# A change to a kernel

A Trainium2 kernel in raw Bass. Each change is traced through the code before it is run; then its result is given, and at the end why.

## The inputs

From the reference program:

~~~python
D_MODEL = 1024
BATCH = 1
SEQ = 1024
DEPTH = 1
HEAD_DIM = 64
D_MIX = D_MODEL
D_ATTN = D_MIX // 2
D_SGU = D_MIX - D_ATTN
N_ATTN_HEADS = D_ATTN // HEAD_DIM
N_SGU_GROUPS = D_SGU // HEAD_DIM
SGU_GROUP_DIM = D_SGU // N_SGU_GROUPS
D_IN_PROJ = 3 * D_ATTN + 2 * D_SGU
DILATED_BRANCHES = ((128, 1), (512, 4), (2048, 16))
SGU_CHUNK = 128
D_FF = 4 * D_MODEL
N_REL_BUCKETS = 32
REL_MAX_DISTANCE = 1024
RMS_EPS = 1e-6
LN_EPS = 1e-5
NEG_INF = -1e30
N_HEADS = 8
N_KV_HEADS = 2
ATTN_WIDTH = N_HEADS * HEAD_DIM
CONV_CH = D_MODEL - ATTN_WIDTH
N_IDX_HEADS = 8
IDX_DIM = 64
TOPK_MAX = 256
CONV_K = 31
D_FF_2 = 4 * D_MODEL
ROPE_THETA = 500000.0
Q_BLOCK = 128
EPS = 1e-6
SPLITS = (ATTN_WIDTH, N_KV_HEADS * HEAD_DIM, N_KV_HEADS * HEAD_DIM,
          N_IDX_HEADS * IDX_DIM, IDX_DIM, N_IDX_HEADS, 2 * CONV_CH)
D_IN = ATTN_WIDTH + 4 * N_KV_HEADS * HEAD_DIM // 2 + N_IDX_HEADS * IDX_DIM + IDX_DIM + N_IDX_HEADS + 2 * CONV_CH
_drawn_inputs = setup_inputs
def setup_inputs(seed=0):
    out = dict(first_inputs(seed))
    for name, value in second_inputs(seed + 1).items():
        if name != "x":
            out[name + "_2"] = value
    return out
def setup_inputs(seed=0):
    import zlib
    import numpy as np
    out = dict(_drawn_inputs(seed))
    spreads = {}
    factors = {'sgu_ln_b': 5.699,
     'b_ada_2': 6.038,
     'g_mix_2': 8.0,
     'conv_b_2': 56.694,
     'conv_norm_g_2': 44.689,
     'conv_norm_b_2': 64.0,
     'g_mlp_2': 8.0,
     'g_final_2': 8.408}
    for name, (base, spread) in spreads.items():
        noise = np.random.default_rng([zlib.crc32(name.encode()), seed]).standard_normal(out[name].shape)
        drawn = base * np.exp(spread * noise) if base else spread * noise
        out[name] = __import__('jax').numpy.asarray(drawn.astype(out[name].dtype))
    for name, factor in factors.items():
        out[name] = (out[name] * factor).astype(out[name].dtype)
    return out
~~~

## The kernel

This version passes the check below. Parts that the changes do not touch are left out, as marked.

~~~python
from contextlib import ExitStack
import numpy as np
import concourse.bass as bass
from concourse import mybir
F32 = mybir.dt.float32
F32R = mybir.dt.float32r
U32 = mybir.dt.uint32
U8 = mybir.dt.uint8
I32 = mybir.dt.int32
ACT = mybir.ActivationFunctionType
ALU = mybir.AluOpType
AX = mybir.AxisListType
P = 128
S = 1024
D = 1024
KT_N = D // P
HALF = 512
NT = S // P
DH = 64
HEADS = 8
ATT = HEADS * DH
# ... lines 22 to 39 left out
IN1, N_IN1 = 0, 20
OUT1 = IN1 + N_IN1
FFN1 = OUT1 + 8
# ... lines 43 to 61 left out
A_RAW = A_SMALL + 2560
A_WHI = A_RAW + 8192
A_WLO = A_WHI + 8192
A_XT = A_WLO + 8192
A_XH = A_XT + 32768
A_XL = A_XH + 32768
A_R = A_XL + 32768
# ... lines 69 to 95 left out
    def __init__(self, sem, n=0):
        self.sem, self.n = sem, n
# ... lines 98 to 104 left out
def build(nc, slabs, ada, xT, vecs, lnrow, sgu_wT, rel_bias, positions, consts, hot, outT, dbg=None):
    ctx = ExitStack()
    def at(name, shape, off, dt=F32):
        return nc.alloc_sbuf_tensor_at(name, shape, dt, offset=off)
    def sem(name):
        return ctx.enter_context(nc.semaphore(name))
    vec = at("vec", [P, N_VEC], A_VEC)
    cst = at("cst", [P, N_CONST], A_CONST)
    ident, swap, ones, flip = (cst[:, n * P:(n + 1) * P] for n in range(4))
# ... lines 114 to 121 left out
    whi = [at(f"whi{b}", [P, KT_N, P], A_WHI + 4096 * b, F32R) for b in range(2)]
    wlo = [at(f"wlo{b}", [P, KT_N, P], A_WLO + 4096 * b, F32R) for b in range(2)]
    XT = at("XT", [P, KT_N, S], A_XT)
    XH = at("XH", [P, KT_N, S], A_XH, F32R)
# ... lines 126 to 136 left out
    QT = at("QT", [P, 4, S], A_R)
    KT = at("KT", [P, 4, S], A_R + 16384)
    NAT = at("NAT", [P, 2, NT, ATT], A_R + 32768)
    TT = [at(f"TT{b}", [P, S], A_XT + 4096 * b) for b in range(2)]
    BIAS = [at(f"BIAS{b}", [P, 1920], A_XT + 8192 + 7680 * b) for b in range(2)]
    TAB = at("TAB", [P, N_TABLE], A_XL + 0)
    HOT = at("HOT", [P, N_TABLE], A_XL + 4 * N_TABLE)
    LNG = at("LNG", [P, 2, ATT], A_XT + 23552)
    SGW = at("SGW", [P, SGU_G, P], A_XT + 27648)
    A_V = A_R + 49152
    VV = at("VV", [P, 2 * NT, ATT], A_V)
    JUNK1 = at("JUNK1", [P, S], A_V + 8 * NT * ATT, mybir.dt.bfloat16)
# ... lines 149 to 156 stand in the diff
    OL = [at(f"OL{b}", [P, S], A_XL + 8192 + 4096 * b) for b in range(2)]
    VONE = [at(f"VONE{b}", [P, 2 * NT, P], A_R + 32768 + 8192 * b) for b in range(2)]
    ATTN = [KT[:, 1, :]] + [QT[:, k, :] for k in range(1, 4)]
    UH = at("UH", [P, KT_N, S], A_R, F32R)
    UL = at("UL", [P, KT_N, S], A_R + 32768, F32R)
    RELU = at("RELU", [P, S], A_R + 65536)
# ... lines 163 to 180 left out
    ANG = [at(f"ANG{b}", [P, S], A_XH + 4096 * b) for b in range(2)]
    TURN, ROUND = at("TURN", [P, S], A_XH + 8192), at("ROUND", [P, S], A_XH + 12288)
    POSI = at("POSI", [P, S], A_XH + 16384, I32)
    M2 = [at(f"M2_{r}", [P, 4, S], A_XH + 16384 * r, F32R) for r in range(2)]
    KS2 = [at(f"KS2_{r}", [P, S], A_COS + 4096 * r, F32R) for r in range(2)]
    KL2 = [at(f"KL2_{r}", [P, S], at_r, F32R) for r, at_r in enumerate((A_COS + 8192, A_XL + 24576))]
# ... lines 187 to 189 left out
    BAND = [at(f"BAND{b}", [P, PHASES * BLOCKS, CB], at_b) for b, at_b in enumerate((A_R + 24576, A_R + 29184, A_R + 33792, A_WHI, A_WLO))]
    VO2 = [at(f"VO2_{r}", [P, NT, P], at_r) for r, at_r in enumerate((A_R + 40960, A_R + 20480))]
# ... lines 192 to 201 left out
    o = A_XT
# ... lines 203 to 213 left out
    assert o <= A_XH
    MASKR = at("MASKR", [P, 3 * P], A_SIG, F32R)
    MK = [at(f"MK{b}", [P, S], at_b, F32R) for b, at_b in enumerate((A_R + 16384, A_SIG))]
    G = [nc.alloc_psum_tensor(f"G{b}", [P, 2, HALF], F32) for b in range(2)]
    TP = [nc.alloc_psum_tensor(f"TP{b}", [P, 2, HALF], F32) for b in range(2)]
    x_spill = nc.dram_tensor("x_spill", [D, S], F32, kind="Internal").ap()
    tab_spill = nc.dram_tensor("tab_spill", [HEADS * N_TABLE], F32, kind="Internal").ap()
# ... lines 221 to 249 left out
    hi_ready, lo_ready = sem("hi_ready"), sem("lo_ready")
    slab_done = sem("slab_done")
# ... lines 252 to 255 left out
    bias_loaded = [sem(f"bias_loaded{b}") for b in range(2)]
    x_hi, x_split = sem("x_hi"), sem("x_split")
    turned_in, turned, turn_out = sem("turned_in"), sem("turned"), sem("turn_out")
    sq_ready, sq_used = sem("sq_ready"), sem("sq_used")
    stat_ready, var_ready, root_ready = sem("stat_ready"), sem("var_ready"), sem("root_ready")
    diag_ready, spread_ready, hf_ready = sem("diag_ready"), sem("spread_ready"), sem("hf_ready")
# ... lines 262 to 268 stand in the diff
    st_ready, st_taken, pt_ready, pt_used = sem("st_ready"), sem("st_taken"), sem("pt_ready"), sem("pt_used")
    sums_out = sem("sums_out")
    inverse_ready, att_scaled = sem("inverse_ready"), sem("att_scaled")
    least_scores, least_taken, shift_ready = sem("least_scores"), sem("least_taken"), sem("shift_ready")
    s2_ready, p2_ready, p2_used = sem("s2_ready"), sem("p2_ready"), sem("p2_used")
    sums2_out, inverse2_ready, att2_scaled = sem("sums2_out"), sem("inverse2_ready"), sem("att2_scaled")
# ... lines 275 to 305 left out
    Gf, TPf = [flat(t) for t in G], [flat(t) for t in TP]
    UNITS2 = [(i, r) for i in range(NT) for r in ((0, 1) if i < NT - 1 else (1, 0))]
    STEPS = [(u, c) for u, (i, r) in enumerate(UNITS2) for c in range(i + 1)]
    last_step = [max(n for n, (v, _) in enumerate(STEPS) if v == u) for u in range(len(UNITS2))]
# ... lines 310 to 340 left out
    def halves(h):
        a, b = slice(0, DH), slice(DH, P)
        return (b, a) if h % 2 else (a, b)
# ... lines 344 to 346 left out
    def near_window(t):
        return min(max(P * t - DH, 0), S - 2 * P)
    def near_keys(back, t):
        return back[:, S - P * (t + 1):S - P * t]
    def far_keys(back, tile):
        c, a = divmod(tile, 2)
        first = S - 1 - c - 4 * (P * a + P - 1)
        return back[:, first:first + 4 * P - 3:4]
    by_class = lambda t: t.rearrange("p (u c) -> p c u", c=4)
    def near_queries(q, t):
        u0 = near_window(t) // 4
        return q.rearrange("p (c u) -> p c u", c=4)[:, :, u0:u0 + DH]
    def guard_out(p):
        return G[p % 2] if p < GUARD_EARLY else TP[0]
    def strip(h, d):
        s_ = STRIP[h % 2][:, 0, :] if d < 4 else STRIP[h % 2][:, 1, :]
        if d < 4:
            offs = [near_window(t) - P * t + P for t in (2 * d, 2 * d + 1)]
            dims = [[offs[1] - offs[0], 2], [1, 4], [4, DH]]
# ... lines 366 to 388 left out
    def _(sp):
# ... lines 390 to 400 left out
        def next_slab(g):
            sp.wait_ge(lo_ready, g - 1)
            load(g, g % 2)
        def load_pairs(first, end):
            with sp.Fori(first, end) as t:
                for j in range(2):
                    sp.wait_ge(lo_ready, t * 2 + (1 + j))
# ... lines 408 to 417 left out
        def to_channels(j, g):
# ... lines 419 to 422 left out
            for at_p in range(PHASES):
                p = PHASES - 1 - at_p
                sp.dma_start(YC[CB * g:CB * (g + 1), j, p * S // PHASES:(p + 1) * S // PHASES],
                             XP[j % 2][CB * at_p:CB * (at_p + 1), g, 0:S // PHASES]).then_inc(conv_out, 16)
# ... lines 427 to 443 left out
    def _(pool):
# ... lines 445 to 449 left out
        pool.dma_start(tab_spill.rearrange("(h n) -> h n", h=HEADS), TAB[0:HEADS, :]).then_inc(tab_stored, 16)
# ... lines 451 to 459 left out
        pool.dma_start(SGW[:, :, :], sgu_wT.rearrange("p (g t) -> p g t", g=SGU_G)).then_inc(sgu_loaded, 16)
        for r in range(2):
            pool.dma_start(LNG[:, r, :], lnrow[r:r + 1, :].broadcast_to([P, ATT])).then_inc(sgu_loaded, 16)
        load_bias(0)
        load_bias(1)
        pool.wait_ge(gated, SGU_G)
# ... lines 466 to 477 stand in the diff
            pool.wait_ge(values_ready, min(h + 3, HEADS))
            if h:
                pool.wait_ge(att_scaled, h)
            pool.tensor_tensor(ATTN[h // 2][own, :], OL[h % 2][own, :], ATTN[h // 2][own, :], ALU.mult).then_inc(att_scaled, 1)
        def head_values(h):
            if h >= 2:
                pool.wait_ge(pt_used, NT * (h - 1))
            if h >= 3:
                pool.wait_ge(att_scaled, h - 2)
            pool.tensor_copy(VONE[h % 2][:, :, h % 2 * DH:(h % 2 + 1) * DH],
                             VV[:, :, h * DH:(h + 1) * DH]).then_inc(values_ready, 1)
        pool.wait_ge(ones_set, 2)
        pool.wait_ge(turned, 20)
        pool.wait_ge(turn_out, 16)
        for b in range(2):
# ... lines 493 to 503 stand in the diff
                load_bias(h + 2)
            if h >= 2:
                head_values(h)
                scale_head(h - 2)
            if 2 <= h + 1 < HEADS:
                pool.wait_ge(st_taken, NT * h)
                load_strips(h + 1)
        scale_head(HEADS - 2)
        scale_head(HEADS - 1)
# ... lines 513 to 531 left out
        with pool.Fori(0, 22) as t:
            for b in range(2):
                pool.wait_ge(ada_loaded[b], t * 16 + 16)
                pool.tensor_tensor(ADA[b][:, :, :], ADA[b][:, :, :],
                                   silc[:, :].unsqueeze(2).broadcast_to([P, KT_N, P]), ALU.mult).then_inc(ada_prod, 1)
                pool.wait_ge(ada_red, t * 2 + (1 + b))
                ada_load(t * 2 + (2 + b), b)
        pool.wait_ge(slab_done, 1 + IN2 - 8)
        pool.dma_start(POSI[:, :], positions.broadcast_to([P, S])).then_inc(pos_loaded, 16)
        for b in range(2):
            pool.wait_ge(ada_loaded[b], 16 * 23)
            pool.tensor_tensor(ADA[b][:, :, :], ADA[b][:, :, :],
                               silc[:, :].unsqueeze(2).broadcast_to([P, KT_N, P]), ALU.mult).then_inc(ada_prod, 1)
            pool.wait_ge(ada_red, 45 + b)
            ada_load(46 + b, b)
        for b in range(2):
            pool.wait_ge(ada_loaded[b], 16 * 24)
            pool.tensor_tensor(ADA[b][:, :, :], ADA[b][:, :, :],
                               silc[:, :].unsqueeze(2).broadcast_to([P, KT_N, P]), ALU.mult).then_inc(ada_prod, 1)
        pool.wait_ge(spilled, 16)
        pool.wait_ge(slab_done, 1 + IN2)
# ... lines 553 to 565 left out
        pool.dma_start(KI[DH:P, :], KI[0:DH, :]).then_inc(ki_doubled, 16)
        for n, i in enumerate(range(TOPK_TILE, NT)):
            pool.wait_ge(idx_added, HEADS * (n + 1))
# ... lines 569 to 571 left out
        pool.wait_ge(idx_scores, HEADS * NQ)
        for r in range(2):
            pool.memset(VO2[r][:, :, DH:P], 1.0).then_inc(ones2_set, 1)
# ... lines 575 to 581 left out
        def scale_unit(u):
            i, r = UNITS2[u]
            pool.wait_ge(inverse2_ready, u + 1)
            for odd in range(2):
                if u or odd:
                    pool.wait_ge(att2_scaled, 2 * u + odd)
                by_head = lambda t: t[0:DH, :].rearrange("p (j q) -> p j q", j=4)[:, odd::2, :]
                own = slice(odd * DH, (odd + 1) * DH)
                pool.tensor_tensor(QT2[own, 2 * r:2 * r + 2, i * P:(i + 1) * P], by_head(OL2[u % 2]), by_head(INV[u % 2]),
# ... lines 591 to 609 left out
    def _(act):
# ... lines 611 to 614 left out
        def hi(g, b, h):
            act.wait_ge(raw_loaded[b], h * 16 + 16)
            if not (isinstance(g, int) and g < 2):
                act.wait_ge(slab_done, g)
            act.activation(whi[b][:, :, :].rearrange("p k n -> p (k n)"), raw[b][:, :], ACT.Copy).then_inc(hi_ready, 1)
        def hi_next(g, b, h):
            hi(g + 1, 1 - b, h + (1 if b else 0))
# ... lines 622 to 638 left out
        hi(0, 0, 0)
        hi(1, 1, 0)
# ... lines 641 to 643 left out
        for q in range(PHASES):
            of_q = slice(CB * q, CB * (q + 1))
            act.activation(eye[of_q, :], ident[of_q, of_q], ACT.Copy).then_inc(eye_ready, 1)
            for g in range(PHASES):
                act.activation(phase_b[of_q, 4 * g:4 * g + 4], vec[CB * g:CB * (g + 1), VCOL["conv_b"]:VCOL["conv_b"] + 4],
                               ACT.Copy).then_inc(eye_ready, 1)
        act.activation(silc[:, :], vec[:, VCOL["c"]:VCOL["c"] + 8], ACT.Silu).then_inc(silc_ready, 1)
        splits(KT_N, 0)
        def to_qk(dst, scale, off):
            def body(m, g, b, h):
                hi_next(g, b, h)
                act.wait_ge(slab_done, g + 2)
                act.activation(dst[:, bass.ds(m + (-off), 1), :].rearrange("p a t -> p (a t)")
                               if not isinstance(m, int) else dst[:, m - off, :],
                               Gf[b], ACT.Copy, scale=scale).then_inc(psum_free[b], 1)
            return body
        def to_tt(func, n0):
            def body(m, g, b, h):
                if isinstance(m, int) and m == n0:
                    hi(g + 2, b, h + 1)
                elif not (isinstance(m, int) and m == n0 + 1):
                    hi_next(g, b, h)
                act.wait_ge(slab_done, g + 2)
# ... lines 667 to 672 left out
        for m in range(4):
            g = IN1 + S_Q1 + m
            hi_next(g, g % 2, g // 2)
            act.wait_ge(slab_done, g + 2)
            act.activation(QT[:, m, :], Gf[g % 2], ACT.Copy, scale=DH ** -0.5).then_inc(psum_free[g % 2], 1)
            if m == 2:
                norm_root()
# ... lines 680 to 693 stand in the diff
            act.activation(QR[m % 2][:, :].rearrange("p (t c) -> p t c", c=P)[:, :, ::-1],
                           QT[:, m, :].rearrange("p (t c) -> p t c", c=P), ACT.Copy, scale=-1.0).then_inc(rounded, 1)
        def operands(h):
            own = halves(h)[0]
            if h < 2:
# ... lines 699 to 707 stand in the diff
                act.wait_ge(row_loaded[h % 2], 64 * (h // 2))
            act.activation(ROW8[h % 2][0:NT, :].rearrange("i (c v) -> i c v", c=4),
                           TP[0][0:NT, 0, 0:P].rearrange("i (v c) -> i c v", c=4), ACT.Copy).then_inc(row_made, 1)
        def sums_copy(h):
            act.wait_ge(pt_used, NT * (h + 1))
            if h >= 2:
                act.wait_ge(att_scaled, h - 1)
            for b in range(2):
                act.activation(OL[h % 2][:, b * HALF:(b + 1) * HALF], TP[1][:, b, :], ACT.Copy).then_inc(sums_out, 1)
        def inverse(h):
            own, other = halves(h)
            act.wait_ge(sums_out, 2 * h + 2)
# ... lines 720 to 725 stand in the diff
            operands(0)
            guard_row(0)
            operands(1)
            round_pair(1)
            for n in range(NT * HEADS):
                h, d = divmod(n, NT)
                if d == 4 and h + 1 < HEADS:
                    guard_row(h + 1)
                act.wait_ge(st_taken, n + 1)
# ... lines 735 to 742 stand in the diff
                    sums_copy(h - 1)
                if d == 3 and h:
# ... lines 745 to 750 stand in the diff
            act.wait_ge(guard_scores, 6 * NT)
            act.wait_ge(att_scaled, 2 * k + 2)
            act.activation(XH[:, k, :], ATTN[k], ACT.Copy).then_inc(x_hi, 1)
        def turned_hi(k0, n, base):
            for k in range(n):
                act.wait_ge(turned, base + k + 1)
                act.activation(XH[:, k0 + k, :], TPf[(base + k) % 2], ACT.Copy).then_inc(x_hi, 1)
        act.wait_ge(slab_done, 1 + OUT1)
# ... lines 759 to 761 left out
        for k in range(2, 4):
            act.wait_ge(st_ready, NT * HEADS)
            attended(k)
        def out_squares(g0, src):
            for m in range(8):
                g = g0 + m
                if m:
                    hi_next(g, g % 2, g // 2)
                    square(m - 1, src, taken(g - 1))
            square(7, src, taken(g))
        out_squares(OUT1, ACC)
        hi_next(FFN1, FFN1 % 2, FFN1 // 2)
# ... lines 774 to 778 left out
        def first_slab(m):
            g = FFN1 + m
            hi(g + 2, g % 2, g // 2 + 1)
            act.wait_ge(slab_done, g + 2)
# ... lines 783 to 787 left out
        def ffn(g0, which):
            def group(grp, last=False):
                for m in range(16):
# ... lines 791 to 793 left out
                    if start and m == (0 if which else 4):
                        hi(g + 2, b, h + 1)
                    elif not (start and m < (2 if which else 6)):
                        hi(grp * 16 + (g + 1), 1 - b, h + (1 if b else 0))
                    if m < 8:
# ... lines 799 to 805 left out
                        else:
                            act.wait_ge(slab_done, grp * 16 + (g + 2))
# ... lines 808 to 810 left out
                        act.activation(UH[:, m, :], (USQ if which else RELU)[:, :], ACT.Copy).then_inc(u_hi, 1)
# ... lines 812 to 819 left out
            if which == 0:
                hi_next(IN2, IN2 % 2, IN2 // 2)
# ... lines 822 to 824 left out
        act.wait_ge(slab_done, 1 + IN2)
# ... lines 826 to 838 left out
        def step(m, func=ACT.Copy, scale=1.0, dst=None, waits=()):
            g = IN2 + m
            if m == 0:
                hi(g + 2, g % 2, g // 2 + 1)
            act.wait_ge(slab_done, g + 2)
# ... lines 844 to 847 left out
            if 0 < m < N_IN2 - 2:
                hi(g + 2, g % 2, g // 2 + 1)
# ... lines 850 to 853 left out
        for i in range(TOPK_TILE, NT):
            for h in range(HEADS):
# ... lines 856 to 858 left out
                act.activation(T2[n % 2][:, 0:P * (i + 1)], Gf[n % 2][:, 0:P * (i + 1)], ACT.Relu,
                               scale=DH ** -0.5).then_inc(idx_relu, 1)
                n += 1
        act.wait_ge(idx_added, HEADS * NQ)
# ... lines 863 to 880 left out
        EARLY = 2 * P
        def query_high(r, cols):
            own = halves(r)[0]
            act.activation(M2[r][own, :, cols], QT2[own, :, cols], ACT.Copy).then_inc(stack_hi, 1)
        count_signs(bits_beside[4])
        for m in range(5, N_IN2):
            if m < S_CONV:
                step(m, dst=T2[m % 2][:, :], scale=-DH ** -0.5 if m < S_K else 1.0, waits=[(roped, m - 1)])
# ... lines 889 to 895 left out
            if m == 12:
                act.wait_ge(roped, 10)
                for r in range(2):
                    for at_p in halves(r):
                        act.activation(KS2[r][at_p, :], KT2[halves(r)[0], :], ACT.Copy).then_inc(stack_hi, 1)
                act.activation(UNIT[:, :], ident, ACT.Copy).then_inc(consts_ready, 1)
                act.activation(MINUS[:, :], ones, ACT.Copy, scale=-1.0).then_inc(consts_ready, 1)
        act.wait_ge(slab_done, 1 + OUT2)
# ... lines 904 to 907 left out
        act.activation(MASKR[:, :], MASK01[:, :], ACT.Copy).then_inc(consts_ready, 1)
# ... lines 909 to 917 left out
        def sums_inverse(u):
# ... lines 919 to 921 left out
            act.activation(OL2[u % 2][:, :], TP[1][:, u % 2, :], ACT.Copy).then_inc(sums2_out, 1)
            act.wait_ge(sums2_out, u + 1)
            act.activation(OL2[u % 2][DH:P, :], OL2[u % 2][DH:P, :], ACT.Ln).then_inc(act_seq, 1)
            aseq.n += 1
            aseq.wait(act)
            act.activation(INV[u % 2][0:DH, :], OL2[u % 2][DH:P, :], ACT.Exp, scale=-1.0).then_inc(inverse2_ready, 1)
        def shift(u):
# ... lines 929 to 933 left out
            for j in range(4):
                act.activation(diagonal(u)[:, j, :], ident, ACT.Copy, scale=least_col[:, 4 * u + j:4 * u + j + 1]).then_inc(shift_ready, 1)
# ... lines 936 to 940 left out
        for n in range(len(STEPS)):
# ... lines 942 to 944 left out
            act.activation(PT2[n % 4][:, :], G[0][:, n % 2, :], ACT.Exp, scale=-1.0).then_inc(p2_ready, 1)
# ... lines 946 to 954 left out
            if n == FIRST_STEP + CONV_STEPS + 2:
                act.wait_ge(conv_used, PE_GROUPS)
                hi(OUT2, OUT2 % 2, OUT2 // 2)
            if n == FIRST_STEP + CONV_STEPS + 3:
                hi(OUT2 + 1, (OUT2 + 1) % 2, (OUT2 + 1) // 2)
# ... lines 960 to 966 left out
        for j in range(4):
# ... lines 968 to 974 left out
            act.activation(XH[:, 4 + j, :].rearrange("p (n q) -> p n q", q=PHASES), in_time(HC[j % 2][:, :]), ACT.Copy).then_inc(x_hi, 1)
        act.wait_ge(att2_scaled, 2 * len(UNITS2))
        for k in range(4):
            act.activation(XH[:, k, :], QT2[:, k, :], ACT.Copy).then_inc(x_hi, 1)
        out_squares(OUT2, XT)
        hi_next(FFN2, FFN2 % 2, FFN2 // 2)
# ... lines 981 to 985 left out
    def _(pe):
        t_sq, t_stat, t_sqr = Tally(sq_used), Tally(stat_ready), Tally(sq_ready)
        t_diag, t_spread = Tally(diag_ready), Tally(spread_ready)
        def product(g, b, h, xh, xl, fresh=None, base=0, before_last=None, order=range(KT_N)):
            pe.wait_ge(lo_ready, g + 1)
            pe.wait_ge(psum_free[b], h + 1)
            for at_k, k in enumerate(order):
                if fresh is not None:
                    pe.wait_ge(fresh, base + at_k + 1)
                if before_last and at_k == KT_N - 1:
                    before_last()
                for n, (w, x) in enumerate(((whi, xh), (whi, xl), (wlo, xh))):
                    for half in range(2):
                        last = pe.matmul(G[b][:, half, :], w[b][:, k, :], x[:, k, half * HALF:(half + 1) * HALF],
# ... lines 1000 to 1006 stand in the diff
                if step < KT_N:
                    pe.wait_ge(fresh, base + step + 1)
                for one, at_k in ((g, step), (g + 1, step - PAIR_LAG)):
# ... lines 1010 to 1015 stand in the diff
                                             start=(at_k == 0 and n == 0), stop=(at_k == KT_N - 1 and n == 2))
                    if at_k == KT_N - 1:
                        last.then_inc(slab_done, 1)
        def fill(n, g):
            pe.wait_ge(lo_ready, g + 1)
            pe.wait_ge(psum_free[g % 2], g // 2 + 1)
            for _ in range(n):
                pe.matmul(G[g % 2][:, 1, :], whi[g % 2][:, 0, :], whi[g % 2][:, 0:4, :], start=True, stop=True)
# ... lines 1024 to 1026 left out
        def columns(src, out, first, last):
            for t in range(NT):
                ins = pe.matmul(out[:, 0, t:t + 1], src[:, t * P:(t + 1) * P], ones[:, 0:1], start=(first and t == 0), stop=last,
# ... lines 1030 to 1042 left out
        def norm_spread(dg):
            t_diag.wait(pe, 1)
            for half in range(2):
                last = pe.matmul(TP[0][:, half, :], ones, dg[:, half * 4:half * 4 + 4, :].rearrange("p t n -> p (t n)"),
# ... lines 1047 to 1055 left out
        for c in range(N_TABLE // HALF):
            last = pe.matmul((G[0], G[1], TP[0])[c // 2][0:HEADS, c % 2, :], RB[0:33, :], HOT[0:33, c * HALF:(c + 1) * HALF],
# ... lines 1058 to 1080 left out
        for m in range(13, 17):
# ... lines 1082 to 1086 left out
            for g in (2 * m - 26, 2 * m - 25):
                if g >= 2:
                    pe.wait_ge(gated, g - 1)
                pe.matmul(TP[g % 2][:, 0, :], SGW[:, g, :], NAT[:, 1, :, g * DH:(g + 1) * DH],
# ... lines 1091 to 1093 left out
        def turn_values(j):
            g = IN1 + S_V1 + j
            pe.wait_ge(psum_free[g % 2], g // 2 + 2)
            for which, keys in ((1, near_keys), (0, far_keys)):
                par = 1 - which
                pe.wait_ge(turn_out, 8 + 2 * j + par - 1)
                for t in range(NT):
                    src = keys(TT[g % 2], t)
# ... lines 1102 to 1117 left out
        def guard(p):
            h, i = divmod(p, NT)
            own = halves(h)[0]
# ... lines 1121 to 1130 left out
            for _ in range(2 if p < NT else 1):
                for half in range(2):
                    last = pe.matmul(guard_out(p)[:, half, :], QR[h // 2 % 2][own, i * P:(i + 1) * P],
                                     KR[h // 2 % 2][own, half * HALF:(half + 1) * HALF], start=True, stop=True)
            last.then_inc(guard_scores, 1)
        def guard_row(h):
            pe.wait_ge(guard_taken, NT * (h + 1))
            pe.matmul(TP[0][0:NT, 0, 0:P], nega[:, NT * (h % 2):NT * (h % 2 + 1)], flip, start=True, stop=True).then_inc(row_ready, 1)
# ... lines 1139 to 1159 stand in the diff
            pe.wait_ge(pt_ready, n + 1)
            if d == 0:
                pe.wait_ge(values_ready, h + 1)
                pe.wait_ge(ones_set, 4)
            if d < 2 and h:
                pe.wait_ge(sums_out, 2 * h - 1 + d)
            for j in range(2):
                p = PT[n % 4][:, j * 2 * P:(j + 1) * 2 * P]
                for b in range(2):
                    if d < 4:
                        t = 2 * d + j
                        u0 = near_window(t) // 4
                        lo_u, hi_u = max(u0, b * P), min(u0 + DH, (b + 1) * P)
                        if lo_u < hi_u:
                            last = pe.matmul(by_class(TP[1][:, b, :])[:, :, lo_u - b * P:hi_u - b * P], VONE[h % 2][:, NT + t, :],
# ... lines 1175 to 1181 left out
        def dilated_attention():
# ... lines 1183 to 1197 left out
            for n in range(NT * HEADS + PV_BEHIND):
                p = n + GUARD_AHEAD
                if n < NT * HEADS:
                    scores_by_key(n)
                if p % NT == 0 and p <= NT * HEADS:
# ... lines 1203 to 1205 left out
                if p < NT * HEADS:
                    guard(p)
        dilated_attention()
        product_pair(OUT1, XH, XL, x_split, 8, order=(4, 5, 6, 7, 0, 1, 2, 3))
        slabs_of(pe, OUT1, 2, 8, x1)
        norm(FFN1, 22)
        def ffn(g0, which, xbase):
            def ada_sum(grp, a):
                pe.wait_ge(ada_red, grp * 12 + (a + 1))
                col = grp * 12 + a
                pe.matmul(TP[1][:, 1, col:col + 1] if isinstance(col, int) else TP[1][:, 1, bass.ds(col, 1)], RED[a % 2][:, :], ones[:, 0:1],
# ... lines 1217 to 1262 left out
        for m in range(5):
# ... lines 1264 to 1270 left out
            if m == 1:
                for t in range(NT):
                    last = pe.transpose(TP[1][:, 0, t * 8:t * 8 + 8], T2[0][DH:DH + 8, t * P:(t + 1) * P],
                                        ident[DH:DH + 8, DH:DH + 8])
# ... lines 1275 to 1280 left out
        for i in range(TOPK_TILE, NT):
            for h in range(HEADS):
                at_p = slice((h % 2) * DH, (h % 2 + 1) * DH)
                if n >= 2:
                    pe.wait_ge(idx_relu, n - 1)
                for c in range(0, i + 1, 4):
                    cw = min(4, i + 1 - c) * P
                    last = pe.matmul(G[n % 2][:, c // 4, 0:cw], QI[at_p, h // 2, i * P:(i + 1) * P],
                                     KI[at_p, c * P:c * P + cw], start=True, stop=True)
# ... lines 1290 to 1335 left out
        def scores_by_key2(n):
            u, c = STEPS[n]
            i, r = UNITS2[u]
            tile, keys = slice(i * P, (i + 1) * P), slice(c * P, (c + 1) * P)
# ... lines 1340 to 1343 left out
            mask = MASKR[:, (i and P) + c * P:(i and P) + (c + 1) * P] if i < TOPK_TILE else MK[i % 2][:, keys]
            out = G[0][:, n % 2, :]
            pe.matmul(out, KS2[r][:, keys], M2[r][:, :, tile], start=True, stop=False)
            pe.matmul(out, KL2[r][:, keys], M2[r][:, :, tile], start=False, stop=False)
            pe.matmul(out, MINUS[:, :], diagonal(u)[:, :, :], start=False, stop=False)
            pe.matmul(out, mask, UNIT[:, :].unsqueeze(1).broadcast_to([P, 4, P]), start=False, stop=True).then_inc(s2_ready, 1)
# ... lines 1350 to 1361 left out
        def conv_means():
# ... lines 1363 to 1365 left out
            for half in range(2):
                for j in range(4):
                    last = pe.matmul(TP[0][:, half, :], ones, YC[:, j, half * HALF:(half + 1) * HALF],
                                     start=(j == 0), stop=(j == 3))
            last.then_inc(conv_mean, 1)
        def sparse_attention():
# ... lines 1372 to 1382 left out
            for n in range(len(STEPS) + PV_BEHIND):
# ... lines 1384 to 1395 left out
                if n == STAT_AT:
                    norm_stat(4, SSQ2, G[1])
# ... lines 1398 to 1406 left out
    def _(dve):
# ... lines 1408 to 1416 left out
        for n, s in enumerate((slab_done, psum_free[0], psum_free[1], usq_ready, mod_col, mod_col)):
            dve.memset(keep[:, n:n + 1], 0).then_inc(s, 1)
        def lo(g, b):
            dve.wait_ge(hi_ready, g + 1)
            dve.tensor_tensor(wlo[b][:, :, :].rearrange("p k n -> p (k n)"), raw[b][:, :],
                              whi[b][:, :, :].bitcast(F32).rearrange("p k n -> p (k n)"), ALU.subtract).then_inc(lo_ready, 1)
# ... lines 1423 to 1436 left out
        def norm(width, eps, tiles=KT_N, sq=SQ, ssq=SSQ, dg=DG, first=0, stat=TP[1], between=None, last_on_pe=False, summed=None):
# ... lines 1438 to 1452 left out
            t_diag.inc(dve.tensor_tensor(dg[:, :, :], ident.unsqueeze(1).broadcast_to([P, NT, P]),
                                         rstd[:, :].unsqueeze(2).broadcast_to([P, NT, P]), ALU.mult))
            t_spread.wait(dve, 1)
        def split_norm(scale, bias, base):
            def low(k):
                dve.wait_ge(x_hi, base + k + 1)
                hi_part = XH[:, k, :].bitcast(F32)
                if bias is None:
                    dve.tensor_tensor(XL[:, k, :], HF[k % 2][:, :], hi_part, ALU.subtract).then_inc(x_split, 1)
                else:
                    dve.scalar_tensor_tensor(out=XL[:, k, :], in0=HF[k % 2][:, :], scalar=bias(k), in1=hi_part,
                                             op0=ALU.add, op1=ALU.subtract).then_inc(x_split, 1)
# ... lines 1465 to 1484 left out
        for b, made in enumerate((Gf[0], Gf[1], TPf[0])):
            last = dve.tensor_scalar(TAB[0:HEADS, b * S:(b + 1) * S], made[0:HEADS, :], -1.0, None, ALU.mult)
        last.then_inc(tab_copied, 1)
        lo(0, 0)
        lo(1, 1)
# ... lines 1490 to 1492 left out
        def only_lo(m, g, b, h):
            lo(g + 1, 1 - b)
# ... lines 1495 to 1499 left out
        def sgu_norm():
# ... lines 1501 to 1508 left out
            for t in range(NT):
                last = dve.tensor_scalar(NAT[:, 1, t, :], NAT[:, 1, t, :], mv3[:, t, 0:1], rstd[:, t:t + 1],
                                         ALU.subtract, ALU.mult)
            seq(last)
        def sgu_affine(r, op):
            last = dve.tensor_tensor(NAT[:, 1, :, :], NAT[:, 1, :, :],
                                     LNG[:, r, :].unsqueeze(1).broadcast_to([P, NT, ATT]), op)
# ... lines 1516 to 1519 left out
        def gate(g):
            dve.wait_ge(mixed_mm, g + 1)
            z = NAT[:, 0, :, g * DH:(g + 1) * DH]
            dve.scalar_tensor_tensor(out=z, in0=TP[g % 2][:, 0, :].rearrange("p (n c) -> p n c", n=NT),
                                     scalar=V("sgu_b", g), in1=z, op0=ALU.add, op1=ALU.mult).then_inc(gated, 1)
        def turned_values(j):
            for which in (1, 0):
# ... lines 1527 to 1533 stand in the diff
            if m == 10:
                sgu_norm()
                dve.wait_ge(sgu_loaded, 48)
            if m == 11:
                sgu_affine(0, ALU.mult)
            if m == 12:
# ... lines 1540 to 1547 left out
        def turned_lo(k0, n, base, xbase, between=None):
            for k in range(n):
# ... lines 1550 to 1553 left out
                dve.tensor_tensor(XL[:, k0 + k, :], TPf[(base + k) % 2], XH[:, k0 + k, :].bitcast(F32),
                                  ALU.subtract).then_inc(x_split, 1)
# ... lines 1556 to 1567 left out
        def biased(n):
# ... lines 1569 to 1571 left out
            dve.wait_ge(st_ready, n + 1)
# ... lines 1573 to 1576 left out
            dve.tensor_tensor(split(PT[n % 4][:, :]), split(G[n % 4 // 2][:, n % 2, :]), strip(h, d), ALU.subtract).then_inc(st_taken, 1)
        def dilated_attention():
            guard(0)
            guard(1)
            turned_lo(4, 4, 16, 8, lambda k: guard(k + 2))
            for p in range(6, GUARD_AHEAD):
                guard(p)
            for n in range(NT * HEADS):
# ... lines 1585 to 1592 stand in the diff
            dve.wait_ge(x_hi, 12 + k + 1)
            if k == 2:
                dve.wait_ge(att_scaled, HEADS)
            dve.tensor_tensor(XL[:, k, :], ATTN[k], XH[:, k, :].bitcast(F32), ALU.subtract).then_inc(x_split, 1)
        for m in range(8):
            g = OUT1 + m
            if m:
                lo(g + 1, (g + 1) % 2)
                add_square(m - 1)
            dve.wait_ge(slab_done, g + 2)
            dve.tensor_copy(ACC[:, m, :], Gf[g % 2]).then_inc(psum_free[g % 2], 1)
        norm(D, RMS_EPS, first=7, between=lambda: lo(FFN1 + 1, (FFN1 + 1) % 2), last_on_pe=True)
        def low_scaled(k):
            dve.wait_ge(x_hi, 16 + k + 1)
            dve.scalar_tensor_tensor(out=XL[:, k, :], in0=XT[:, k, :], scalar=V("g_pre_ffn", k),
                                     in1=XH[:, k, :].bitcast(F32), op0=ALU.mult, op1=ALU.subtract).then_inc(x_split, 1)
# ... lines 1609 to 1612 left out
        for k in range(2, KT_N):
            if k == 4:
                lo(FFN1 + 2, FFN1 % 2)
# ... lines 1616 to 1618 left out
        norm(D, RMS_EPS, first=KT_N, between=lambda: lo(FFN1 + 3, (FFN1 + 1) % 2))
# ... lines 1620 to 1624 left out
        def angles(m):
# ... lines 1626 to 1628 left out
            if m in (9, 12):
                quarter = 0.25 if m == 9 else 0.0
                seq(dve.tensor_scalar(ROUND[:, :], TURN[:, :], float(1 / (2 * np.pi)), quarter, ALU.mult, ALU.add))
                seq(dve.tensor_scalar(ROUND[:, :], ROUND[:, :], MAGIC, MAGIC, ALU.add, ALU.subtract))
# ... lines 1633 to 1642 left out
        def ffn(g0, which, scale):
            def group(grp, first=False, last=False):
                for m in range(16):
                    g, b = g0 + m, (g0 + m) % 2
                    start = isinstance(grp, int) and grp == 0
                    if start and which == 0 and m < 2:
                        lo(g + 4, b)
                    elif start and m == (0 if which else 4):
                        lo(g + 2, b)
                    elif not (start and m < (2 if which else 6)):
                        lo(grp * 16 + (g + 1), 1 - b)
# ... lines 1654 to 1659 left out
                    if m < 8:
# ... lines 1661 to 1666 left out
                        elif which == 0:
                            dve.wait_ge(slab_done, grp * 16 + (g + 2))
# ... lines 1669 to 1680 left out
                        dve.tensor_tensor(UL[:, m, :], (USQ if which else RELU)[:, :], UH[:, m, :].bitcast(F32),
                                          ALU.subtract).then_inc(u_split, 1)
                    else:
                        if last and m > 8:
                            add_square(m - 9, SQF, SSQF)
                        dve.wait_ge(slab_done, grp * 16 + (g + 2))
# ... lines 1687 to 1703 left out
        for r, name in enumerate(("g_mix", "g_mlp")):
# ... lines 1705 to 1707 left out
        norm(D, RMS_EPS, KT_N, SQF, SSQF, DGF, first=7, between=lambda: lo(IN2 + 1, (IN2 + 1) % 2), last_on_pe=True)
# ... lines 1709 to 1727 left out
        for m in range(1, 5):
            lo(IN2 + m + 1, (IN2 + m + 1) % 2)
            rope(m - 1, KI[:, :] if m == 1 else QI[:, m - 2, :])
            if m == 1:
                dve.wait_ge(wi_turned, 1)
                seq(dve.tensor_scalar(wi[:, :], TP[1][:, 0, 0:8 * NT], float(np.float32(HEADS ** -0.5)), None, ALU.mult))
        rope(4, QI[:, 3, :])
        lo(IN2 + 6, (IN2 + 6) % 2)
        n = 0
        for i in range(TOPK_TILE, NT):
            sc = SC[:, score_at(i):score_at(i + 1)]
            for h in range(HEADS):
# ... lines 1740 to 1748 left out
        tiles = [(n, i, SC[:, score_at(i):score_at(i + 1)]) for n, i in enumerate(range(TOPK_TILE, NT))]
        t_bit, t_counted = Tally(cand_ready), Tally(act_counted)
        def count(which, op, level):
            for r, n in enumerate(which):
# ... lines 1753 to 1792 left out
        def select_mask(i):
# ... lines 1794 to 1806 left out
            dve.scalar_tensor_tensor(out=MK[i % 2][:, 0:w], in0=out_of, scalar=BIG, in1=equal, op0=ALU.mult,
                                     op1=ALU.subtract).then_inc(masks_made, 1)
            dve.wait_ge(masks_made, i - TOPK_TILE + 1)
        def key_low(r, cols=slice(0, S)):
            own = halves(r)[0]
            dve.wait_ge(stack_hi, 2 * r + 2)
            if r:
                dve.wait_ge(slab_done, 1 + OUT2)
            for at_p in halves(r):
                dve.tensor_tensor(KL2[r][at_p, cols], KT2[own, cols], KS2[r][own, cols].bitcast(F32), ALU.subtract).then_inc(stack_lo, 1)
        EARLY = 2 * P
        def query_low(r, cols):
            own, other = halves(r)
            dve.wait_ge(stack_hi, 4 + r + (1 if cols.start == 0 else 3))
            dve.tensor_tensor(M2[r][other, :, cols], QT2[own, :, cols], M2[r][own, :, cols].bitcast(F32), ALU.subtract).then_inc(stack_lo, 1)
        def band(n):
# ... lines 1823 to 1826 left out
            if n == PHASES:
                dve.wait_ge(slab_done, 1 + OUT2)
# ... lines 1829 to 1832 left out
            dve.tensor_tensor(band_of(n)[:, :, :], eye[:, :].unsqueeze(1).broadcast_to([P, PHASES * BLOCKS, CB]),
                              WT[j > 0][:, j, g, :].unsqueeze(2).broadcast_to([P, PHASES * BLOCKS, CB]), ALU.mult).then_inc(band_ready, 1)
# ... lines 1835 to 1838 left out
        for m in range(5, 19):
            if m < N_IN2 - 2:
                lo(IN2 + m + 2, (IN2 + m + 2) % 2)
            if 6 <= m <= 10:
                rope(m - 1, QT2[:, m - 6, :] if m < 10 else KT2[:, :])
            if m == 11:
                dve.wait_ge(v2_turned, 1)
                for r in range(2):
                    dve.tensor_copy(VO2[r][:, :, 0:DH], TPf[1].rearrange("p (t c) -> p t c", t=NT)[:, :, r * DH:(r + 1) * DH]).then_inc(v2_ready, 1)
# ... lines 1848 to 1864 left out
        first_cols, rest = slice(0, EARLY), slice(EARLY, S)
# ... lines 1866 to 1904 left out
        for u in range(-MIN_AHEAD, len(UNITS2)):
# ... lines 1906 to 1918 left out
            if u == -2:
                query_low(0, rest)
                band(4)
            if u == -1:
                key_low(1, rest)
                query_low(1, rest)
                band(5)
        for g in (OUT2, OUT2 + 1):
            lo(g, g % 2)
# ... lines 1928 to 1933 left out
        norm(ATT, RMS_EPS, 4, SQ2, SSQ2, DG2, first=4, stat=G[1])
# ... lines 1935 to 1937 left out
        for j in range(4):
            dve.wait_ge(x_hi, 32 + j + 1)
            dve.tensor_tensor(XL[:, 4 + j, :].rearrange("p (n q) -> p n q", q=PHASES), in_time(HC[j % 2][:, :]),
                              XH[:, 4 + j, :].bitcast(F32).rearrange("p (n q) -> p n q", q=PHASES), ALU.subtract).then_inc(x_split, 1)
        dve.wait_ge(att2_scaled, 2 * len(UNITS2))
        dve.wait_ge(p2_used, len(STEPS))
        for k in range(4):
            dve.wait_ge(x_hi, 36 + k + 1)
            dve.tensor_tensor(XL[:, k, :], QT2[:, k, :], XH[:, k, :].bitcast(F32), ALU.subtract).then_inc(x_split, 1)
        dve.wait_ge(x_back, 16)
        for m in range(8):
# ... lines 1949 to 1952 left out
            dve.wait_ge(slab_done, g + 2)
# ... lines 1954 to 1970 left out
def kernel(**inputs):
# ... lines 1972 to 1975 left out
    one, pair = P, DH
# ... lines 1977 to 2024 left out
~~~

## The check

Each version is built for the chip and then run in the instruction-level simulator with its race detector on. The run must end, and the outputs must be finite and agree with the reference within bounds. A version can fail by a data race, a semaphore race, a deadlock, NaN or inf, wrong values, a read of memory that it has not written, or a refusal by the build. The simulator fills memory that was never written with NaN and refuses most reads of bytes that still belong to an earlier tile. The race detector takes semaphore waits and drains, with what follows from them, as order. Queue order serves between TensorE's matmuls and transposes, except in the row-tile case below; on another engine it does not order a compute instruction's write after an earlier compute instruction's read, whatever the distance. It also counts as data races, when nothing orders them, two engines on one PSUM bank and 32-partition quadrant, reads included; two matmuls from different row tiles of one tiling mode into one bank and quadrant; and two Pool instructions in which different Q7 cores both read or both write the same 16 partitions, the cores being counted from each operand's start partition. A wait on an engine's compute instruction covers its earlier compute instructions. Most reads of SBUF or PSUM bytes last written under another tensor's name are refused, padding included.

## Change 1, to the kernel above

~~~diff
--- before.py
+++ after.py
@@ -149,8 +149,10 @@
     assert A_V + 8 * NT * ATT + 2 * S <= nc.sbuf_usable_end
     STRIP = [at(f"STRIP{b}", [P, 2, 384], A_XT + 23552 + 3072 * b) for b in range(2)]
     ROW8 = [at(f"ROW8_{b}", [P, P], A_XT + 29696 + 512 * b) for b in range(2)]
-    KA = [at(f"KA{b}", [P, S], A_XT + 4096 * b) for b in range(2)]
-    QA = [at(f"QA{b}", [P, S], A_XH + 8192 + 4096 * b) for b in range(2)]
+    KH = [at(f"KH{b}", [P, S], A_XT + 4096 * b, F32R) for b in range(2)]
+    QHL = [at(f"QHL{b}", [P, S], A_XH + 8192 + 4096 * b, F32R) for b in range(2)]
+    KLO = [at(f"KLO{b}", [P, S], A_WLO + 4096 * b, F32R) for b in range(2)]
+    QHR = [at(f"QHR{b}", [P, S], A_WHI + 4096 * b, F32R) for b in range(2)]
     QR = [at("QR0", [P, S], A_XH, F32R), at("QR1", [P, S], A_R, F32R)]
     KR = [at("KR0", [P, S], A_XH + 4096, F32R), at("KR1", [P, S], A_R + 16384, F32R)]
     PT = [at(f"PT{b}", [P, HALF], A_XL + 2048 * b) for b in range(4)]
@@ -262,7 +264,7 @@
     strip_loaded = [sem(f"strip_loaded{b}") for b in range(2)]
     row_loaded = [sem(f"row_loaded{b}") for b in range(2)]
     rounded, operands_ready, ones_set = sem("rounded"), sem("operands_ready"), sem("ones_set")
-    zeros_set = sem("zeros_set")
+    zeros_set, lows_ready = sem("zeros_set"), sem("lows_ready")
     values_ready = sem("values_ready")
     guard_scores, guard_taken = sem("guard_scores"), sem("guard_taken")
     row_ready, row_made = sem("row_ready"), sem("row_made")
@@ -466,12 +468,31 @@
         load_strips(0)
         load_strips(1)
         pool.wait_ge(turned, 16)
+        pool.wait_ge(slab_done, 1 + OUT1)
         for b in range(2):
-            pool.memset(KA[b][DH:P, :], 0.0).then_inc(zeros_set, 1)
-            pool.memset(QA[b][DH:P, :], 0.0).then_inc(zeros_set, 1)
+            other = halves(b)[1]
+            one = ones[other, :].unsqueeze(1).broadcast_to([DH, NT, P])
+            for t in (KLO, QHR):
+                pool.tensor_tensor(t[b][other, :].rearrange("p (t c) -> p t c", c=P), one, one, ALU.subtract).then_inc(zeros_set, 1)
         pool.wait_ge(zeros_set, 4)
         for b in range(2):
-            pool.memset(KA[b][DH:DH + 1, :], 1.0).then_inc(ones_set, 1)
+            row = halves(b)[1].start
+            one = ones[row:row + 1, :].unsqueeze(1).broadcast_to([1, NT, P])
+            pool.tensor_tensor(KLO[b][row:row + 1, :].rearrange("p (t c) -> p t c", c=P), one, one, ALU.mult).then_inc(ones_set, 1)
+        def low_parts(h):
+            own, other = halves(h)
+            pool.wait_ge(operands_ready, 4 * (h + 1))
+            pool.tensor_tensor(KLO[h % 2][own, ::-1], KT[own, h // 2, :], KH[h % 2][own, ::-1].bitcast(F32),
+                               ALU.subtract).then_inc(lows_ready, 1)
+            in_class = lambda t: t.rearrange("p (c u) -> p c u", c=4)
+            pool.wait_ge(ones_set, 4)
+            pool.wait_ge(values_ready, max(h, 2))
+            if h > 2:
+                pool.wait_ge(att_scaled, h - 2)
+            pool.wait_ge(lows_ready, 2 * h + 1)
+            pool.tensor_tensor(in_class(QHL[h % 2][other, :]), by_class(QT[own, h // 2, :]),
+                               in_class(QHL[h % 2][own, :].bitcast(F32)), ALU.subtract).then_inc(lows_ready, 1)
+            pool.wait_ge(lows_ready, 2 * h + 2)
         def scale_head(h):
             own = halves(h)[0]
             pool.wait_ge(inverse_ready, h + 1)
@@ -493,11 +514,13 @@
             head_values(b)
             pool.memset(VONE[b][:, :, (1 - b) * DH:(2 - b) * DH], 1.0).then_inc(ones_set, 1)
         for h in range(HEADS):
+            low_parts(h)
             pool.wait_ge(row_made, h + 1)
             if h >= 2:
                 pool.wait_ge(st_ready, NT * (h - 1))
+            row = halves(h)[1].start
             for c in range(4):
-                pool.dma_start(QA[h % 2][DH:DH + 1, c * 2 * P:(c + 1) * 2 * P],
+                pool.dma_start(QHR[h % 2][row:row + 1, c * 2 * P:(c + 1) * 2 * P],
                                ROW8[h % 2][0:NT, c * 32:(c + 1) * 32]).then_inc(row_loaded[h % 2], 16)
             if h + 2 < HEADS:
                 pool.wait_ge(guard_taken, NT * (h + 1))
@@ -680,14 +703,16 @@
         slabs_of(act, IN1, S_K1, S_V1, to_qk(KT, 1.0, S_K1))
         for j in range(4):
             g = IN1 + S_V1 + j
-            hi_next(g, g % 2, g // 2)
+            if j < 3:
+                hi_next(g, g % 2, g // 2)
             act.wait_ge(slab_done, g + 2)
             act.wait_ge(turned, 8 if j < 2 else 8 + 2 * (j - 1))
             act.activation(TT[g % 2][:, ::-1], Gf[g % 2], ACT.Copy).then_inc(psum_free[g % 2], 1)
         def round_pair(m):
             if m == 1:
                 act.wait_ge(rounded, 2)
-                act.wait_ge(operands_ready, 4)
+                act.wait_ge(operands_ready, 8)
+                act.wait_ge(lows_ready, 4)
             if m >= 2:
                 act.wait_ge(guard_scores, 2 * NT * (m - 1))
             act.activation(KR[m % 2][:, :], KT[:, m, :], ACT.Copy).then_inc(rounded, 1)
@@ -699,9 +724,11 @@
                 act.wait_ge(turned, 16)
             else:
                 act.wait_ge(st_ready, NT * (h - 1))
-            act.activation(KA[h % 2][0:DH, ::-1], KT[own, h // 2, :], ACT.Copy).then_inc(operands_ready, 1)
-            act.activation(QA[h % 2][0:DH, :].rearrange("p (c u) -> p c u", c=4), by_class(QT[own, h // 2, :]),
-                           ACT.Copy).then_inc(operands_ready, 1)
+            for at_p in halves(h):
+                act.activation(KH[h % 2][at_p, ::-1], KT[own, h // 2, :], ACT.Copy).then_inc(operands_ready, 1)
+            for q in (QHL, QHR):
+                act.activation(q[h % 2][own, :].rearrange("p (c u) -> p c u", c=4), by_class(QT[own, h // 2, :]),
+                               ACT.Copy).then_inc(operands_ready, 1)
         def guard_row(h):
             act.wait_ge(row_ready, h + 1)
             if h >= 2:
@@ -720,6 +747,8 @@
             act.activation(OL[h % 2][other, :], OL[h % 2][other, :], ACT.Ln).then_inc(act_seq, 1)
             aseq.n += 1
             aseq.wait(act)
+            if h < 2:
+                act.wait_ge(lows_ready, 2 * (h + 3))
             act.activation(ATTN[h // 2][own, :], OL[h % 2][other, :], ACT.Exp, scale=-1.0).then_inc(inverse_ready, 1)
         def dilated_attention():
             act.preload_act_table_set("natural_log_exp_and_others")
@@ -735,8 +764,9 @@
                 act.activation(PT[n % 4][:, :], PT[n % 4][:, :], ACT.Exp).then_inc(pt_ready, 1)
                 if n in (10, 26):
                     round_pair(n // 16 + 2)
-                if n == 40:
-                    hi_next(OUT1, OUT1 % 2, OUT1 // 2)
+                if n == NT * (HEADS - 1) + 1:
+                    act.wait_ge(st_ready, NT * (HEADS - 1))
+                    hi(OUT1, OUT1 % 2, OUT1 // 2)
                 if d == 1 and 1 <= h < HEADS - 1:
                     operands(h + 1)
                 if d == 2 and h:
@@ -745,6 +775,8 @@
                     inverse(h - 1)
                 if n in (52, 60):
                     attended(n // 8 - 6)
+            act.wait_ge(st_ready, NT * HEADS)
+            hi(OUT1 + 1, (OUT1 + 1) % 2, (OUT1 + 1) // 2)
             sums_copy(HEADS - 1)
             inverse(HEADS - 1)
         def attended(k):
@@ -1000,7 +1032,7 @@
                                          start=(at_k == 0 and n == 0), stop=(at_k == KT_N - 1 and n == 2))
             last.then_inc(slab_done, 1)
         def product_pair(g, xh, xl, fresh, base, order=range(KT_N)):
-            pe.wait_ge(lo_ready, g + 2)
+            pe.wait_ge(lo_ready, g + 1)
             for one in (g, g + 1):
                 pe.wait_ge(psum_free[one % 2], one // 2 + 1)
             for step in range(KT_N + PAIR_LAG):
@@ -1010,6 +1042,8 @@
                     if not 0 <= at_k < KT_N:
                         continue
                     b, k = one % 2, order[at_k]
+                    if (one, at_k) == (g + 1, 0):
+                        pe.wait_ge(lo_ready, g + 2)
                     for n, (w, x) in enumerate(((whi, xh), (whi, xl), (wlo, xh))):
                         for half in range(2):
                             last = pe.matmul(G[b][:, half, :], w[b][:, k, :], x[:, k, half * HALF:(half + 1) * HALF],
@@ -1139,21 +1173,24 @@
         def scores_by_key(n):
             h, d = divmod(n, NT)
             if d == 0:
-                pe.wait_ge(operands_ready, 2 * (h + 1))
+                pe.wait_ge(operands_ready, 4 * (h + 1))
+                pe.wait_ge(lows_ready, 2 * (h + 1))
                 pe.wait_ge(row_loaded[h % 2], 64 * (h // 2 + 1))
                 pe.wait_ge(ones_set, 2)
             if n == 0:
                 pe.wait_ge(guard_taken, GUARD_EARLY)
             if n >= 4:
                 pe.wait_ge(st_taken, n - 3)
-            k, q = KA[h % 2][:, :], QA[h % 2][:, :]
             for j in range(2):
-                if d < 4:
-                    keys, queries = near_keys(k, 2 * d + j), near_queries(q, 2 * d + j)
-                else:
-                    c = d - 4
-                    keys, queries = far_keys(k, 2 * c + j), q[:, c * 2 * P:(c + 1) * 2 * P]
-                last = pe.matmul(G[n % 4 // 2][:, n % 2, j * 2 * P:(j + 1) * 2 * P], keys, queries, start=True, stop=True)
+                for n_part, (k, q) in enumerate(((KH, QHL), (KLO, QHR))):
+                    k, q = k[h % 2][:, :], q[h % 2][:, :]
+                    if d < 4:
+                        keys, queries = near_keys(k, 2 * d + j), near_queries(q, 2 * d + j)
+                    else:
+                        c = d - 4
+                        keys, queries = far_keys(k, 2 * c + j), q[:, c * 2 * P:(c + 1) * 2 * P]
+                    last = pe.matmul(G[n % 4 // 2][:, n % 2, j * 2 * P:(j + 1) * 2 * P], keys, queries,
+                                     start=(n_part == 0), stop=(n_part == 1))
             last.then_inc(st_ready, 1)
         def weighted_values(n):
             h, d = divmod(n, NT)
@@ -1527,7 +1564,7 @@
                 dve.wait_ge(turned, 8 + 2 * j + 2 - which)
                 dve.tensor_copy(VV[:, which * NT:(which + 1) * NT, j * P:(j + 1) * P], TPf[1 - which].rearrange("p (t c) -> p t c", t=NT)).then_inc(turn_out, 1)
         for m in range(20):
-            if m:
+            if 0 < m < N_IN1 - 1:
                 lo(IN1 + m + 1, (m + 1) % 2)
             if 2 <= m < 10:
                 turned_tile(m - 2)
@@ -1585,8 +1622,9 @@
                 biased(n)
                 if n + GUARD_AHEAD < NT * HEADS:
                     guard(n + GUARD_AHEAD)
-                if n == NT * HEADS - 6:
-                    lo(OUT1 + 1, (OUT1 + 1) % 2)
+                if n == NT * HEADS - 5:
+                    lo(OUT1, OUT1 % 2)
+            lo(OUT1 + 1, (OUT1 + 1) % 2)
         dilated_attention()
         dve.wait_ge(pt_used, NT * HEADS)
         for k in range(4):
~~~

### Trace

1. The hunks in order:
   - KA/QA become KH, QHL (same bytes, F32R) plus KLO at `A_WLO` and QHR at `A_WHI`, the slab-weight bytes.
   - New semaphore `lows_ready`.
   - Pool builds zeros and a row of ones by `tensor_tensor`, and gains `low_parts`.
   - Pool calls `low_parts(h)` and sends the row into QHR.
   - ACT skips `hi` of slab 20 at j=3; `round_pair(1)` waits more.
   - `operands` writes four pieces.
   - `inverse` waits on `lows_ready` for h<2.
   - ACT issues `hi(20)` at n=57 and `hi(21)` after the loop.
   - `product_pair` splits its `lo_ready` wait.
   - `scores_by_key` does two accumulating matmuls per j.
   - DVE skips `lo(20)` at m=19, then does it at n=59, and `lo(21)` after the loop.

2. Arithmetic. Even h: own = 0:64, other = 64:128. KH holds rounded K in both halves. QHL holds rounded Q in own and Q minus it in other. KLO holds K minus rounded K in own, and zeros with a row of ones at `other.start`; QHR holds rounded Q in own, and zeros with the guard row there. The sum is Kh·Qh + Kh·Ql + Kl·Qh + row. Odd h swaps the halves, and buffer h%2 keeps the same halves for every head. `KLO[own, ::-1]` subtracts `KH[own, ::-1]`, which is K in forward order, so orders agree. The guard row, rounded to F32R, is one shift per query in near and far steps alike, so it cancels between numerator and sums. The values hold.

3. PSUM. j takes 256 columns of one bank. Part 0 has start=True, part 1 start=False, and j=0 is finished before j=1's start clears the bank's bits. By the Trainium skill's PSUM page the clear leaves data alone. Both parts use all 128 rows, so no row-tile pair arises.

4. Operand legality. Pool `tensor_tensor` reads F32 `ones` in SBUF and writes F32R; none touches PSUM. The row DMA goes from F32 to F32R, which is a cast; the skill's DMA page ties casts to GpSimd issue, and `pool.dma_start` is that. Shapes: 256 elements against [8, 32], as before.

5. Are weight bytes free when QHR and KLO are first written? Slab 19 is the last of IN1. Pool has `pool.wait_ge(slab_done, 1 + OUT1)` = 21: the initial memset gives 1, twenty slabs give 20. ACT's `operands(0)` follows `turned` 16; `turn_values(3)` waits `psum_free` after slab 19 was taken, so all products are past. DVE's `lo(19)` read of whi precedes `lo_ready` 20, which product 19 awaited. With `j < 3` the last early `hi` is 19; with `m < 19` the last early `lo` is 19. Closed.

6. First reads. PE waits `operands_ready` 4(h+1), `lows_ready` 2(h+1), `row_loaded`, `ones_set` 2. Pool waited `zeros_set` 4 before the ones rows, so `ones_set` 2 covers the zeros. KH[both], QHL[own], QHR[own] are four increments per head. Every byte is written under its own name.

7. Rewriting for h>=2. ACT waits `st_ready` 8(h-1), so PE has left head h-2; Pool's `low_parts(h)` waits `operands_ready` 4(h+1), which follows that. Pool's old reads of KH and QHL precede `lows_ready`, which PE awaited. Row DMA keeps its `st_ready` wait.

8. Does anything overwrite K or Q before Pool reads it? QR1 and KR1 lie on QT[:,0] and KT[:,0]; `round_pair(1)` waits `operands_ready` 8 and `lows_ready` 4, covering heads 0 and 1. ATTN[0] is KT[:,1]: `inverse(0)` overwrites head 2's K and waits `lows_ready` 6; `inverse(1)` waits 8, covering head 3. ATTN[1..3] are QT[:,1..3]; `inverse(2)` follows the scores of head 2, whose PE wait includes `lows_ready` 6, and likewise each later head. Closed.

9. Do the new waits close a cycle?
   - Start: ACT `round_pair(1)` needs `low_parts(1)`. Pool iteration 0 needs `row_made` 1 and `guard_taken` 8; ACT's `guard_row(0)` comes earlier on ACT and itself implies `guard_taken` 8. `operands(1)` also precedes.
   - n=11: `inverse(0)` needs `low_parts(2)`, which needs `operands_ready` 12 from n=9, `row_made` 2 from n=4, `guard_taken` 16 and `st_taken` 8. No printed line among these awaits ACT's n=11.
   - n=19: `inverse(1)` needs `low_parts(3)`: `inverse_ready` 1 from n=11, `st_taken` 16, `operands_ready` 16 from n=17, `row_made` 3 from n=12, all earlier on ACT.
   - Last: `low_parts(7)` waits `att_scaled` 5, given by `scale_head(4)` in iteration 6, after `inverse(4)` at n=43; PE's scores 56 follow. `values_ready` 7 comes from `head_values(6)`, also iteration 6.

   GUARD_AHEAD, PV_BEHIND and some bodies of these loops are left out.

10. Pool against itself, with cores counted from operand starts. `low_parts(0)` first piece starts at partition 0, as do the VONE copies and memsets, so cores agree. Its second piece writes 64:128 from start 64: `ones_set` 4, `values_ready` 2 and `lows_ready` 1 are awaited first. `low_parts(1)` begins after `lows_ready` 2. At h=3 the first piece is on 64:128; `head_values(2)` was awaited inside `scale_head(0)` by `values_ready` 3, and `scale_head(0)` is on 0:64. The second piece writes 0:64 after `att_scaled` 1. At h=4, `scale_head(1)` is on 64:128 while the first piece starts at 0. The zero builds for b=0 and b=1 are on disjoint halves; the ones rows wait for 4, and the kept `ones_set` 2 wait precedes the copies.

11. Returning the weight bytes. At n=57 ACT waits `st_ready` 56: heads 0 to 6 are scored, so QHR[0] and KLO[0], last used by head 6, are dead. `hi(20, 0, 10)` waits `raw_loaded[0]` 176, which matches load 20. DVE `lo(20)` at n=59 waits `hi_ready` 21, inheriting `st_ready` 56. `hi(21)` waits `st_ready` 64, and `lo(21)` waits `hi_ready` 22. ACT at n=57 needs only `st_taken` 58, so DVE does not wait on itself. SP's load 21 waits `lo_ready` 20, met early; load 22 waits 21.

12. `product_pair` waits `lo_ready` 21, then 22 before slab 21's first matmul, which reads whi[1]. At OUT2 DVE does both `lo` in order. XH[:,2:4], the bytes of QHL, are rewritten by `attended(2)`, `attended(3)` after `st_ready` 64.

13. Nothing found fails. The riskiest new access is ACT's `inverse(0)` writing over KT[:,1], closed by `act.wait_ge(lows_ready, 2 * (h + 3))`; next is the reuse of the weight bytes, closed by the `st_ready` 56 and 64 waits. What remains is unseen lines, such as any filler matmul on slab 20's weights during attention, and the builder's view of strided F32R operands. The forecast is a pass.

Verdict before the run: it passes the check (chance of passing: 77 in 100).

### Result

The version passed the check.

## Why change 1 passed

A near version read memory that it had not written, or went out of bounds:

~~~text
RuntimeError: Attempt to read data for sbuf tensor KLO0_95 (id: 52) accessed memory that's potentially conflicting with
  - FILL0_99 (line 108, 
~~~

From that version to this one:

~~~diff
--- before.py
+++ after.py
@@ -154,5 +154,4 @@
     KLO = [at(f"KLO{b}", [P, S], A_WLO + 4096 * b, F32R) for b in range(2)]
     QHR = [at(f"QHR{b}", [P, S], A_WHI + 4096 * b, F32R) for b in range(2)]
-    FILL = [at(f"FILL{n}", [P, S], (A_WLO, A_WHI)[n % 2] + 4096 * (n // 2)) for n in range(4)]
     QR = [at("QR0", [P, S], A_XH, F32R), at("QR1", [P, S], A_R, F32R)]
     KR = [at("KR0", [P, S], A_XH + 4096, F32R), at("KR1", [P, S], A_R + 16384, F32R)]
@@ -473,10 +472,12 @@
         for b in range(2):
             other = halves(b)[1]
-            for rest in FILL[2 * b:2 * b + 2]:
-                pool.memset(rest[other, :], 0.0).then_inc(zeros_set, 1)
+            one = ones[other, :].unsqueeze(1).broadcast_to([DH, NT, P])
+            for t in (KLO, QHR):
+                pool.tensor_tensor(t[b][other, :].rearrange("p (t c) -> p t c", c=P), one, one, ALU.subtract).then_inc(zeros_set, 1)
         pool.wait_ge(zeros_set, 4)
         for b in range(2):
             row = halves(b)[1].start
-            pool.memset(FILL[2 * b][row:row + 1, :], 1.0).then_inc(ones_set, 1)
+            one = ones[row:row + 1, :].unsqueeze(1).broadcast_to([1, NT, P])
+            pool.tensor_tensor(KLO[b][row:row + 1, :].rearrange("p (t c) -> p t c", c=P), one, one, ALU.mult).then_inc(ones_set, 1)
         def low_parts(h):
             own, other = halves(h)
~~~

The unused halves of the score operands are where this could most easily break. `scores_by_key` multiplies all 128 partitions of `KLO` and `QHR`, but `low_parts` and `operands` fill only the `own` half of each. The other 64 partitions lie in slab-weight bytes last written as `wlo` and `whi`, so they must be written again under the new names.

The line that does this is `pool.tensor_tensor(t[b][other, :]..., one, one, ALU.subtract)` for `t in (KLO, QHR)`. It writes 1 − 1 = 0. The line with `ALU.mult` then writes 1 × 1 = 1 into `KLO`'s row. Both take `ones` as source and name the tensor that the matmul reads. PE's kept `pe.wait_ge(ones_set, 2)` follows `zeros_set` 4, so the values are there in time.

The near version put the same 0.0 and 1.0 at the same addresses through the alias `FILL`. Its message says that a read of `KLO0_95` conflicts with `FILL0_99`; `FILL[0]` starts at `A_WLO`, as `KLO[0]` does. The reader is likely PE's matmul, since no printed Pool or ACT line reads `KLO`. The deciding rule comes from the check's statement, and the message shows it: most reads of bytes last written under another tensor's name are refused.

The trace in hindsight. The forecast was right. Step 6 decided it: "Every byte is written under its own name", with zeros, ones row, own halves and guard row each given a writer and a wait. It states in one sentence what the near version broke; step 13 ranks other accesses as riskier.

Recounted: `slab_done` 21, `psum_free[1]` 11, `operands_ready` 8, 12 and 16, `lows_ready` 6 and 8, `raw_loaded[0]` 176, `inverse(4)` at n=43, `st_ready` 56 and 64.

Step 9 rested on left-out GUARD_AHEAD, PV_BEHIND and bodies, and step 5 took the slab indices as the names imply. The pass settles both of step 13's doubts for the simulator: a filler matmul on slab 20's weights, and strided F32R operands. It settles nothing about the chip.

To carry over. When scratch operands are laid over other tensors' bytes and a matmul reads all their partitions, check that the padding and constant rows are written through the very tensor name that is read. The right values at the right address under an alias are refused by this checker when such a matmul reads them.
